# A change to a kernel

A Trainium2 kernel in raw Bass. Each change is traced through the code before it is run; then its result is given, and at the end why.

## The inputs

From the reference program:

~~~python
D_MODEL = 1024
BATCH = 1
SEQ = 512
DEPTH = 2
N_META = 16
MLA_HEADS = 8
Q_LORA = 384
KV_LORA = 256
QK_NOPE = 64
QK_ROPE = 32
V_HEAD = 64
ROPE_THETA = 10000.0
Q_BLOCK = 128
HG_HEADS = 4
HG_KDIM = 128
HG_VDIM = 128
HG_CHUNK = 64
D_FF = 2816
EPS = 1e-6
NEG_BIG = -1e30
F_MIN = 1e-20
MLA_WIDTH = MLA_HEADS * V_HEAD
HG_FWIDTH = HG_HEADS * HG_KDIM
HG_WIDTH = HG_HEADS * HG_VDIM
IN_SPLITS = (Q_LORA, KV_LORA, QK_ROPE, HG_FWIDTH, HG_FWIDTH, HG_WIDTH, HG_WIDTH, D_MODEL, D_MODEL)
D_IN = sum(IN_SPLITS)
DEPTH_2 = 1
SSM_WIDTH = D_MODEL // 2
SSM_GROUP = 16
SSM_GROUPS = SSM_WIDTH // SSM_GROUP
SSM_STATE = 64
N_HEADS = 8
HEAD_DIM = 64
ATTN_WIDTH = N_HEADS * HEAD_DIM
KV_DIM = HEAD_DIM
IDX_HEADS = 4
IDX_DIM = 64
INDEX_TOPK = 256
N_BRANCH = 2
D_FF_2 = -(-8 * D_MODEL // (3 * 256)) * 256
RMS_EPS = 1e-6
DT_MIN = 1e-3
DT_MAX = 1e-1
IN_SIZES = (SSM_WIDTH, ATTN_WIDTH, KV_DIM, KV_DIM, IDX_HEADS * IDX_DIM, IDX_DIM, IDX_HEADS, N_BRANCH * D_MODEL)
def setup_inputs(seed=0):
    out = dict(first_inputs(seed))
    for name, value in second_inputs(seed + 1).items():
        if name != "x":
            out[name + "_2"] = value
    return out
def setup_inputs(seed=0):
    import zlib
    import numpy as np
    out = dict(_drawn_inputs(seed))
    spreads = {}
    factors = {'ffn1_norm': 3.308,
     'mix_norm': 3.058,
     'q_norm': 8.0,
     'kv_norm': 8.0,
     'hg_lb_raw': 2.827,
     'hg_norm': 4.759,
     'ffn2_norm': 3.972,
     'norm1_g_2': 4.723,
     'A_re_2': 64.0,
     'A_im_2': 36.392,
     'log_dt_2': 36.976,
     'B_re_2': 51.296,
     'B_im_2': 51.168,
     'C_re_2': 51.352,
     'C_im_2': 51.816,
     'b_glu_2': 44.317,
     'q_norm_g_2': 8.0,
     'k_norm_g_2': 8.0,
     'idx_k_norm_g_2': 7.672,
     'norm2_g_2': 3.569}
    for name, (base, spread) in spreads.items():
        noise = np.random.default_rng([zlib.crc32(name.encode()), seed]).standard_normal(out[name].shape)
        drawn = base * np.exp(spread * noise) if base else spread * noise
        out[name] = __import__('jax').numpy.asarray(drawn.astype(out[name].dtype))
    for name, factor in factors.items():
        out[name] = (out[name] * factor).astype(out[name].dtype)
    return out
~~~

## The kernel

This version passes the check below. Parts that the changes do not touch are left out, as marked.

~~~python
from contextlib import ExitStack
import itertools
import numpy as np
import concourse.bass as bass
from concourse import mybir
F32 = mybir.dt.float32
F32R = mybir.dt.float32r
I32 = mybir.dt.int32
ALU = mybir.AluOpType
ACT = mybir.ActivationFunctionType
AX = mybir.AxisListType.X
P = 128
D = 1024
KD = D // P
N_META, SEQ = 16, 512
T1 = N_META + SEQ
DEPTH = 2
EPS = 1e-6
HEADS = 8
# ... lines 20 to 23 left out
HG = 4
DFF = 2816
FT = DFF // P
SEGS = (8, 8, 6)
GRP, STATE, PCH = 32, 64, 16
CH = 8
# ... lines 30 to 41 left out
U_WO = U_PROJ + 16
U_F2 = U_WO + KD
# ... lines 44 to 46 left out
U_IN2 = 0
U_GATE2 = 13
U_GLU = U_GATE2 + 16
U_PROJ2 = U_GLU + 4
# ... lines 51 to 57 left out
SPL, PAIRS = 4, 2
AHEAD = 3
TT1 = [(0, 16)] + [(16 + 128 * i, 128) for i in range(4)]
TT2 = [(128 * i, 128) for i in range(4)]
C_ID, C_CAUSAL, C_ROT, C_SWAP, C_BD, C_ONES = (128 * i for i in range(6))
# ... lines 63 to 67 left out
C_PH = C_KIDX + CH + 1
C_EPS = C_PH + 6
NCONST = C_EPS + 4
V_GAIN = 0
V_LAYER = 72
V_D, V_BG, V_QG, V_KG, V_IG = 92, 96, 100, 101, 102
NVEC = 104
# ... lines 75 to 88 left out
def build(nc, a, out):
    with ExitStack() as ctx:
# ... lines 91 to 97 left out
        hT = at("hT", [P, KD, T1])
        xh = at("xh", [P, KD, T1], F32R)
        xl = at("xl", [P, KD, T1], F32R)
# ... lines 101 to 106 left out
        ah = at("ah", [P, KD, T1], F32R)
        al = at("al", [P, KD, T1], F32R)
        HK = at("HK", [P, HG, T1], F32, oa)
        HQ = at("HQ", [P, HG, T1], F32, oa + 4 * T1 * 4)
        HF = at("HF", [P, HG, T1], F32, oa + 8 * T1 * 4)
# ... lines 112 to 114 left out
        rstd = at("rstd", [P, T1])
        con = at("con", [P, NCONST])
        vec = at("vec", [P, NVEC])
        s5v = at("s5v", [P, NS5])
        lpar = at("lpar", [P, DEPTH, 14])
        pcur = at("pcur", [P, 14])
        gcur = at("gcur", [P, 4 * KD])
        nmx = at("nmx", [P, 48])
# ... lines 123 to 129 left out
        rstd2 = at("rstd2", [P, SEQ])
# ... lines 131 to 137 left out
        R = at("R", [P, 13120])
# ... lines 139 to 142 left out
        ident, causal, rotm, swap, bd64, ones = (cc(o) for o in (C_ID, C_CAUSAL, C_ROT, C_SWAP, C_BD, C_ONES))
        eps = con[:, C_EPS:C_EPS + 4]
        mask_i = con[:, C_MASK:C_MASK + 1024].bitcast(I32).rearrange("p (l t) -> p l t", l=8)
        pair = [ctx.enter_context(nc.psum_tensor(f"pair{i}", [P, 2, 512], F32)) for i in range(PAIRS)]
        aux45 = ctx.enter_context(nc.psum_tensor("aux45", [P, 2, 512], F32))
        aux67 = ctx.enter_context(nc.psum_tensor("aux67", [P, 2, 512], F32))
        sb = [pair[i][:, 1, :] for i in range(2)]
        bank = [aux45[:, 0, :], aux45[:, 1, :], aux67[:, 0, :], aux67[:, 1, :]]
# ... lines 151 to 153 left out
        S = {n: ctx.enter_context(nc.semaphore(n)) for n in ("apart warm s5v_in gate_sig gates_in split_hi split_done gemm_done evacuated norm_act x_ready ss_done rms_done rstd_ok "
                  "silu_done a_done ahi_done a_ready sig_done m_done mhi_done m_ready consts_in params_in "
                  "dve_step act_step cur_ok rot_done rope_ready rope_copied vt_done vt_copied "
                  "hg_act s5_pre kd_ready lv_done merged_lv kq_ready kht_done kht_copied ds_done s_ready o_done o_evac "
# ... lines 158 to 164 stand in the diff
        def landed(l, k, i=0):
            return ((B2 // SPL + k // SPL if l is None else l * (LAYER // SPL) + k // SPL) + i + 1) * 16
        def U(l, k, i=0):
            return (B2 + k if l is None else l * LAYER + k) + i * 4
        def apart(eng):
            eng.sem_inc(S["apart"], 1)
        def halves(ap, th):
            return ap.rearrange("p (a t) -> p a t", a=2)
# ... lines 173 to 176 left out
        def tm(i, n=T1):
            return tmp[:, i * T1:i * T1 + n]
        GS, US, A32, SG, SQ, SQA = range(6)
        SQ2 = (SQ, GS)
        ROPED = (SQ, SQA, A32)
        HSQ, HRMS = (SQ, SQA), (GS, SG)
        MB = (A32, US)
        NORMS = 5
        TILES = KD + KQ + KKV + KD + KD
# ... lines 186 to 189 left out
        oT = R[:, 11008:13120].rearrange("p (j t) -> p j t", j=4)
# ... lines 191 to 202 left out
        uT = R[:, 0:2048].rearrange("p (j t) -> p j t", j=4)
        q2 = R[:, 2048:4096].rearrange("p (j t) -> p j t", j=4)
        kk2 = R[:, 4096:4608]
        vtk = R[:, 4608:5120].rearrange("p (c v) -> p c v", c=4)
        vw = R[:, 5120:5632]
        qi2 = R[:, 5632:6656].rearrange("p (j t) -> p j t", j=2)
        ki2 = R[:, 6656:7168]
# ... lines 210 to 220 left out
        WT = S5P[:, 1152:2176].rearrange("p (g r) -> p g r", g=8)
        TO = S5P[:, 2176:3200].rearrange("p (g r) -> p g r", g=8)
# ... lines 223 to 228 stand in the diff
        relb = [ybuf, z_out]
# ... lines 230 to 232 left out
        gates2 = gat[:, 0:2 * KD * SEQ].rearrange("p (m t) -> p m t", t=SEQ)
# ... lines 234 to 256 left out
            return (N_META, SEQ) if l == DEPTH - 1 else (0, T1)
# ... lines 258 to 272 stand in the diff
        class Attn:
# ... lines 274 to 292 left out
        at2 = Attn(TT2, "dsa", (aux45[:, 0:1, :], aux45[:, 1:2, :]))
# ... lines 294 to 315 left out
            def ffn(l, ub, gate, up, down, up0, hold=False):
                f0, k = 0, ub
                for nf in SEGS:
                    with sp.Fori(0, nf // 2) as i:
                        for j in range(2):
                            load(l, k + 2 * j, cols(gate, l, 0, KD, (f0 + j) * P + i * (2 * P)), KD, i)
                            if hold and f0 == j == 0:
                                sp.wait_ge(h_in[3], 16)
                            load(l, k + 2 * j + 1, cols(up, l, 0, KD, up0 + (f0 + j) * P + i * (2 * P)), KD, i)
                    k += 2 * nf
                    with sp.Fori(0, KD // 4) as i:
                        for j in range(4):
                            load(l, k + j, cols(down, l, f0, nf, j * P + i * (4 * P)), nf, i)
                    k += KD
                    f0 += nf
# ... lines 331 to 361 left out
        def _(pool):
            pool.sem_inc(S["gemm_done"], SPL)
            pool.sem_inc(S["evacuated"], PAIRS)
            def split(l, k, kt, i=0):
                n = kt * P
                pool.wait_ge(S["split_hi"], U(l, k, i) + 1)
                nc.gpsimd.tensor_tensor(wl[:, k % SPL, 0:n], raw[:, k % SPL, 0:n], wh[:, k % SPL, 0:n].bitcast(F32),
                                        ALU.subtract).then_inc(S["split_done"], 1)
            def run(l, k, kts, turns):
# ... lines 371 to 380 stand in the diff
                ffn(l, U_F1)
# ... lines 382 to 386 left out
                run(l, U_HG, [KD] * 4, 4)
# ... lines 388 to 405 stand in the diff
                            tabs[0] += 1
                            pool.wait_ge(S["tab_ok"], tabs[0])
                        else:
# ... lines 409 to 435 stand in the diff
            run(None, U_WO2, [KD] * 4, 2)
            ffn(None, U_F3)
        @block.tensor
        def _(pe):
            def gemm(l, k, kt, xs, th, i=0, ready=None, t0=0, sums=None, part=None, alone=False):
# ... lines 441 to 471 left out
                if part[-1] == kt - 1:
# ... lines 473 to 479 stand in the diff
                mm.then_inc(S["ss_done"], 1)
            def ffn(l, ub, fi, x0, T, nrm):
# ... lines 482 to 505 left out
            def wo(l, ub, th, m0):
                with pe.Fori(0, KD // 4) as i:
# ... lines 508 to 514 stand in the diff
                    i, h = A.at(n)
                    st, sz = tt[i]
                    K = st + sz
# ... lines 518 to 569 left out
                for n in range(A.n):
# ... lines 571 to 579 left out
# ... lines 580 to 586 stand in the diff
# ... lines 587 to 693 left out
            x2 = KD + DEPTH * TILES
            th = SEQ // 2
            def norm2(j):
                pe.wait_ge(S["n2_sq"], j + 1)
# ... lines 698 to 703 stand in the diff
                pe.wait_ge(S["n2_done"], 1)
# ... lines 705 to 717 left out
            def responses(b):
# ... lines 719 to 722 left out
                mm.then_inc(S["mk_done"], 1)
# ... lines 724 to 730 stand in the diff
                    pe.wait_ge(S["evacuated"], U(None, U_IN2 + VW) + 1 + PAIRS)
# ... lines 732 to 741 left out
# ... lines 742 to 751 stand in the diff
# ... lines 752 to 773 left out
# ... lines 774 to 780 stand in the diff
                        xs = (xh, xl)
                    elif k < U_PROJ2:
                        xs = (ah, al)
                        pe.wait_ge(S["gl_ready"], kk + 1)
                    else:
                        xs = (ah[:, 4:8, :], al[:, 4:8, :])
                        pe.wait_ge(S["yo_ready"], DEPTH * 8 + kk + 1)
                    gemm(None, k, kt, xs, th, part=(kk,))
# ... lines 789 to 795 stand in the diff
        @block.scalar
        def _(act):
# ... lines 798 to 805 left out
            def ahead(l, k, i=0, turns=1):
                kts = KT2 if l is None else KT1 + KT1[:AHEAD]
                if k + AHEAD < len(kts):
                    first = 0 if turns > 1 else 4 * i if isinstance(i, int) else 0
                    n = {kts[k + AHEAD + first + 4 * t] for t in range(turns)}
                    assert len(n) == 1
                    hi(l, k + AHEAD, i, P * n.pop())
# ... lines 813 to 815 left out
            def rms(n, T, width, dst, pa=aux45, e=0, f=1.0):
                act.wait_ge(S["ss_done"], n + 1)
                nc.scalar.activation(halves(dst[:, 0:T], T), pa[:, :, 0:T // 2], ACT.Sqrt, scale=1.0 / (width * f * f),
                                     bias=eps[:, e:e + 1]).then_inc(S["rms_done"], 1)
            def units(l, k, n):
                with act.Fori(0, n // 4) as i:
                    for j in range(4):
                        ahead(l, k + j, i, n // 4)
# ... lines 824 to 831 stand in the diff
                            act.wait_ge(S["evacuated"], U(l, k + 2 * j, i) + 1 + PAIRS)
                            nc.scalar.activation(tm(SG, T), tm(GS, T), ACT.Silu).then_inc(S["silu_done"], 1)
                            ahead(l, k + 2 * j, i, turns)
                            act.wait_ge(S["a_done"], n + 1)
                            nc.scalar.activation(ah[:, bass.ds(j + i * 2, 1), 0:T].rearrange("p o t -> p (o t)"), tm(A32, T),
                                                 ACT.Copy).then_inc(S["ahi_done"], 1)
                            ahead(l, k + 2 * j + 1, i, turns)
                    peel = nf != KD
                    with act.Fori(0, nf // 2 - peel) as i:
# ... lines 841 to 865 stand in the diff
                    ahead(l, ub + m)
# ... lines 867 to 888 left out
            def v_copies(dst, base):
# ... lines 890 to 896 stand in the diff
                    st, sz = tt[i]
                    K = st + sz
                    act.wait_ge(sm["max_done"], n + 1)
                    if n >= 2:
                        act.wait_ge(sm["pt_done"], rounds_until(A, n - 2))
                    if K > 512:
# ... lines 903 to 909 stand in the diff
# ... lines 910 to 925 left out
            for l in range(DEPTH):
# ... lines 927 to 1003 left out
# ... lines 1004 to 1026 stand in the diff
            nc.scalar.activation(rstd2[:, :], rstd2[:, :], ACT.Sqrt, scale=1.0 / D, bias=eps[:, 3:4]).then_inc(S["rms_done"], 1)
            def gates(g0, g1):
                for g in range(g0, g1):
                    gate(None, U_GATE2, g, SEQ, DEPTH)
# ... lines 1031 to 1035 left out
            def rms2(j):
# ... lines 1037 to 1045 stand in the diff
                nc.scalar.activation(tm(SG, SEQ).rearrange("p (j c) -> p j c", j=CH), uT[:, j, :].rearrange("p (c j) -> p j c", j=CH),
# ... lines 1047 to 1077 left out
            for j in range(13):
# ... lines 1079 to 1096 left out
                if j == 9:
# ... lines 1098 to 1110 stand in the diff
                for k in range(CH):
                    act.dma_start(yscr[b * P:(b + 1) * P].rearrange("(g c) j n -> c g j n", c=PCH)[:, :, k, :],
                                  ybuf[k * PCH:(k + 1) * PCH, :].rearrange("p (g c) -> p g c", g=8)).then_inc(S["y_out"], 16)
            for b in range(4):
# ... lines 1115 to 1122 left out
                if b < 3:
# ... lines 1124 to 1130 stand in the diff
                    for j in range(4):
# ... lines 1132 to 1153 left out
                if 0 <= j < 4:
                    act.wait_ge(S["gl_in"], 4 + j + 1)
# ... lines 1156 to 1162 stand in the diff
                nc.scalar.activation(ah[:, j, 0:SEQ], oT[:, j, 0:SEQ], ACT.Copy).then_inc(S["oth"], 1)
# ... lines 1164 to 1168 left out
        def _(dve):
# ... lines 1170 to 1173 left out
                v.tensor_tensor(halves(dst, th), psum_pair(0 if alone else k, th), halves(scale, th), ALU.mult).then_inc(S["evacuated"], 1)
            def evac_tanh(k, dst, gate):
                dve.wait_ge(S["gemm_done"], U(None, k) + 1 + SPL)
                v.scalar_tensor_tensor(dst, gate, 1.0, psum_pair(k, SEQ // 2).rearrange("p a t -> p (a t)"), ALU.add, ALU.mult).then_inc(S["evacuated"], 1)
# ... lines 1178 to 1183 left out
                return v.scalar_tensor_tensor(lo, src, gain, hi.bitcast(F32), ALU.mult, ALU.subtract).then_inc(S["x_ready"], 1)
            def inv_rms(n, T, dst, count=None):
                dve.wait_ge(S["rms_done"], n + 1)
                v.reciprocal(dst[:, 0:T], dst[:, 0:T]).then_inc(S["rstd_ok"], 1)
                dve.wait_ge(S["rstd_ok"], n + 1 if count is None else count)
            def add_residual(l, k, m, factor, T, i=0):
                dve.wait_ge(S["gemm_done"], U(l, k, i) + 1 + SPL)
# ... lines 1191 to 1210 stand in the diff
                            evac(l, k + 2 * j, tm(GS, T), rstd[:, 0:T], th, i)
# ... lines 1212 to 1216 left out
                            fsl = bass.ds(j + i * 2, 1)
# ... lines 1218 to 1226 stand in the diff
                    else:
# ... lines 1228 to 1238 left out
            def merged(l, ub, gates, T, m0):
# ... lines 1240 to 1242 left out
                for m in range(KD):
# ... lines 1244 to 1251 left out
                    v.tensor_tensor(buf, buf, gates[:, m, :], ALU.add).then_inc(S["m_done"], 1)
# ... lines 1253 to 1259 stand in the diff
                    i, h = A.at(n)
                    st, sz = tt[i]
# ... lines 1262 to 1268 stand in the diff
                    chunks = A.chunks[n]
# ... lines 1270 to 1295 left out
                for n in range(A.n):
# ... lines 1297 to 1303 left out
                    if n >= 1 and (n - 1) % HEADS == HEADS - 1:
                        normalise(A.at(n - 1)[0])
# ... lines 1306 to 1311 stand in the diff
            for m in range(KD):
# ... lines 1313 to 1497 left out
            def discretise():
# ... lines 1499 to 1507 stand in the diff
                step(v.tensor_scalar(th8, th8, 1.0 / (2 * np.pi), None, ALU.mult))
                v.tensor_tensor(MG[:, :, :], art.unsqueeze(2).broadcast_to([P, GRP, CH + 1]), kidx, ALU.mult).then_inc(S["s5_pre"], 1)
                yield
# ... lines 1511 to 1519 stand in the diff
                for n in range(4):
# ... lines 1521 to 1526 left out
# ... lines 1527 to 1533 stand in the diff
# ... lines 1534 to 1538 left out
                for n, (dst, x1, x2, op) in enumerate(((Dr, Br, Bi, ALU.subtract), (Di, Bi, Br, ALU.add))):
                    step(v.tensor_tensor(b_t, x2, cib, ALU.mult))
                    step(v.tensor_tensor(dst, x1, crb, ALU.mult))
                    ins = v.tensor_tensor(dst, dst, b_t, op)
                    if n == 0:
                        step(ins)
# ... lines 1545 to 1564 stand in the diff
            dve.wait_ge(S["f_var"], 1)
            v.tensor_tensor(halves(rstd2[:, :], th), aux67[:, :, 0:th], halves(rstd2[:, :], th), ALU.add).then_inc(S["f_var"], 1)
            dve.wait_ge(S["rms_done"], n2 + 1)
            v.reciprocal(rstd2[:, :], rstd2[:, :]).then_inc(S["rstd_ok"], 1)
            dve.wait_ge(S["rstd_ok"], n2)
# ... lines 1570 to 1577 stand in the diff
                v.scalar_tensor_tensor(t, t, vec[:, g:g + 1], tm(US, SEQ), ALU.mult, ALU.mult).then_inc(S["n2_done"], 1)
                dve.wait_ge(S["n2_done"], j + 1)
            def gates(g0, g1):
                for g in range(g0, g1):
                    gate(None, U_GATE2, g, SEQ, DEPTH, rstd2[:, :])
# ... lines 1583 to 1588 left out
                    v.tensor_scalar(negm[i], relb[n % 2][:, 0:K], w, None, ALU.mult).then_inc(S["rel_used"], 1)
                else:
                    v.scalar_tensor_tensor(negm[i], relb[n % 2][:, 0:K], w, negm[i], ALU.mult, ALU.add).then_inc(S["rel_used"], 1)
# ... lines 1592 to 1600 left out
                    v.tensor_scalar(negq[i], negm[i], TAKEN * 0.5, NEG, ALU.is_gt, ALU.mult).then_inc(S["negm_ok"], 1)
            selection = select()
            def pick(n):
                for _ in range(n):
                    next(selection, None)
# ... lines 1606 to 1616 left out
            for j in range(13):
# ... lines 1618 to 1628 left out
                    v.tensor_copy(negq[0], causal).then_inc(S["negm_ok"], 1)
                if j == K2 + 2:
                    norm2(1)
# ... lines 1632 to 1647 stand in the diff
                v.tensor_tensor(x1t, bank[0], tmp[:, 0:512], ALU.mult)
# ... lines 1649 to 1658 left out
                v.tensor_tensor(S65[:, :, 1:NCH + 1], x1t.rearrange("p (g c) -> p g c", g=8), x2t.rearrange("p (g c) -> p g c", g=8),
                                ALU.subtract).then_inc(S["st_ok"], 1)
# ... lines 1661 to 1669 stand in the diff
                    if k < U_GLU:
                        gates(k - U_GATE2, k - U_GATE2 + 1)
                    elif k < U_PROJ2:
                        dve.wait_ge(S["gemm_done"], U(None, k) + 1 + SPL)
                        v.tensor_copy(halves(glu[k - U_GLU], th), psum_pair(k, th)).then_inc(S["evacuated"], 1)
                    else:
                        if k == U_PROJ2:
                            dve.wait_ge(S["gates_in"], DEPTH * 16 + 16)
                        gated(None, k, k - U_PROJ2, gates2, SEQ)
# ... lines 1679 to 1690 stand in the diff
# ... lines 1691 to 1700 left out
                if PROJ_AT - 4 <= n < PROJ_AT:
# ... lines 1702 to 1708 stand in the diff
# ... lines 1709 to 1759 left out
    u, q2, k2, v2, qi, ki, wi, gates = np.split(w, np.cumsum([512, 512, 64, 64, 256, 64, 4]), axis=1)
# ... lines 1761 to 1787 left out
~~~

## The check

Each version is built for the chip and then run in the instruction-level simulator with its race detector on. The run must end, and the outputs must be finite and agree with the reference within bounds. A version can fail by a data race, a semaphore race, a deadlock, NaN or inf, wrong values, a read of memory that it has not written, or a refusal by the build. The simulator fills memory that was never written with NaN and refuses most reads of bytes that still belong to an earlier tile.

## Change 1, to the kernel above

~~~diff
--- before.py
+++ after.py
@@ -158,7 +158,7 @@
                   "hgsq hgss hgrms yb_in ybhi yo_ready oth "
                   "u_perm u_out u_in s5_par tab_ok wt_done wt_copied mk_done mk_copied toep_in x_done z_ok zs_done st_ok "
                   "y_done y_sb y_out y_in gl_in gl_act gl_sig gl_hi gl_ready "
-                  "n2_sq n2_ss n2_rms n2_inv n2_done f_var pool_step coef_ok rel_done is_done rel_used negm_ok stored").split()}
+                  "sq_act sq_ok n2_sq n2_ss n2_rms n2_inv n2_done f_var pool_step coef_ok rel_done is_done rel_used negm_ok rq_ok stored").split()}
         uscr = nc.dram_tensor("u_scratch", [SEQ, CH, NCH], F32, kind="Internal").ap()
         yscr = nc.dram_tensor("y_scratch", [SEQ, CH, NCH], F32, kind="Internal").ap()
         gscr = nc.dram_tensor("gate_scratch", [2 * KD, P, T1], F32, kind="Internal").ap()
@@ -223,6 +223,7 @@
         MK = S5P[0:PCH, 3200:4224].rearrange("p (g r) -> p g r", g=8)
         S65 = S5P[:, 4224:4744].rearrange("p (g c) -> p g c", g=8)
         Uc = S5P[:, 4744:6792].rearrange("p (g c) -> p g c", g=GRP)
+        rq = s5v[:, 0:HEADS * len(TT2)]
         yT = R[:, 7168:9216].rearrange("p (j t) -> p j t", j=4)
         glu = [R[:, o:o + 512] for o in (9216, 9728, 10240, 5120)]
         z_out = tmp[:, 2624:3136]
@@ -258,15 +259,19 @@
         IN2 = (10, 11, 12, 9, 8, 0, 1, 2, 3, 4, 5, 6, 7)
         KI, VW, K2, U0, Q0 = 2, 3, 4, 5, 9
         EARLY = 2
-        LATE = EARLY + 8
-        MORE2 = [(U_GATE2 + g, KD) for g in range(LATE, 16)] + [(U_GLU + j, 4) for j in range(4)] + [(U_PROJ2 + m, 4) for m in range(KD)]
+        LATE = EARLY + 7
+        MORE2 = [(U_GATE2 + g, KD) for g in range(LATE, 16)] + [(U_GLU + j, 4) for j in range(4)] + [(U_PROJ2 + m, 4) for m in range(KD - 2)]
         GELU_AT, GLU_AT, PROJ_AT = 9, 14, 24
         def slices2(n):
+            if n == 0:
+                return 8, 3
             if n == GELU_AT + 1:
                 return 6, 3
             if n < GLU_AT:
                 return 2, 1
-            return (2, 2) if n < GLU_AT + 4 or n >= PROJ_AT else (0, 0)
+            if n < GLU_AT + 4:
+                return 2, 2
+            return (2, 1) if n >= PROJ_AT else (0, 0)
         pbuf = [tmp[:, i * T1:(i + 1) * T1] for i in range(2)]
         ptbuf = [tmp[:, 2 * T1 + i * 640:2 * T1 + (i + 1) * 640].rearrange("p (c t) -> p c t", c=5) for i in range(2)]
         osb = tmp[:, 2336:2848]
@@ -371,10 +376,15 @@
                 with pool.Fori(0, turns) as i:
                     for j in range(4):
                         split(l, k + j, kts[j], i)
-            def ffn(l, ub):
+            def ffn(l, ub, beside=None):
                 k = ub
-                for nf in SEGS:
-                    run(l, k, [KD] * 4, nf // 2)
+                for g, nf in enumerate(SEGS):
+                    if beside is not None and g == len(SEGS) - 1:
+                        for j in range(2 * nf):
+                            split(l, k + j, KD)
+                            next(beside, None)
+                    else:
+                        run(l, k, [KD] * 4, nf // 2)
                     run(l, k + 2 * nf, [nf] * 4, KD // 4)
                     k += 2 * nf + KD
             for l in range(DEPTH):
@@ -388,18 +398,25 @@
                 run(l, U_GATE, [KD] * 4, 4)
                 run(l, U_PROJ, [4] * 4, 4)
                 run(l, U_WO, [KD] * 4, 2)
-                ffn(l, U_F2)
+                if l < DEPTH - 1:
+                    ffn(l, U_F2)
             pstep = Seq(pool, S["pool_step"])
             def tables(b):
+                if b == 0:
+                    pool.wait_ge(S["coef_ok"], 1)
                 for tab, na, nb, xr, xi, kn in ((WW[b % 2], 0, 1, Dr, Di, CH), (EE[b % 2], 2, 3, Cr, Ci, CH + 1)):
+                    if b >= 2:
+                        pool.wait_ge(S["mk_done" if kn == CH else "y_done"], b - 1)
                     for g0, n in ((0, 8),) if kn == CH else ((0, 4), (4, 4)):
                         sh = [P, n, kn, PCH]
                         gs = slice(8 * b + g0, 8 * b + g0 + n)
                         part, t = tab[:, g0:g0 + n], bt[:, 0:n * kn * PCH].rearrange("p (g k c) -> p g k c", g=n, k=kn)
                         pstep(nc.gpsimd.tensor_tensor(t, PT[:, nb, gs, 0:kn].unsqueeze(3).broadcast_to(sh),
                                                       xi[:, gs, :].unsqueeze(2).broadcast_to(sh), ALU.mult))
+                        yield
                         pstep(nc.gpsimd.tensor_tensor(part, PT[:, na, gs, 0:kn].unsqueeze(3).broadcast_to(sh),
                                                       xr[:, gs, :].unsqueeze(2).broadcast_to(sh), ALU.mult))
+                        yield
                         add = nc.gpsimd.tensor_tensor(part, part, t, ALU.add)
                         if g0 + n == 8:
                             add.then_inc(S["tab_ok"], 1)
@@ -409,27 +426,28 @@
                             pstep(add)
                         yield
             tabs = [0]
-            ahead_of = {0: tables(0), 1: tables(1)}
+            tab = [tables(b) for b in range(4)]
+            ffn(DEPTH - 1, U_F2, tab[0])
+            for _ in tab[0]:
+                pass
+            def more(b, n):
+                for _ in range(n):
+                    next(tab[b], None)
             for j in range(13):
                 split(None, U_IN2 + j, KD)
-                if j == 1:
-                    pool.wait_ge(S["coef_ok"], 1)
-                if 1 <= j < 4:
-                    next(ahead_of[0])
-                if j in (6, 8, 10):
-                    next(ahead_of[1])
-            for _ in itertools.chain(ahead_of[0], ahead_of[1]):
-                pass
-            for g in range(EARLY):
+                if j >= 1:
+                    more(1, 1)
+            for g in range(EARLY + 3):
                 split(None, U_GATE2 + g, KD)
-            for b in range(4):
-                split(None, U_GATE2 + EARLY + 2 * b, KD)
-                split(None, U_GATE2 + EARLY + 2 * b + 1, KD)
-                if b < 2:
-                    pool.wait_ge(S["y_done"], b + 1)
-                    for _ in tables(b + 2):
-                        pass
-            for g in range(LATE, 16):
+                if g < 3:
+                    more(2, 1)
+            more(2, 3)
+            split(None, U_GATE2 + EARLY + 3, KD)
+            more(2, 4)
+            split(None, U_GATE2 + EARLY + 4, KD)
+            more(3, 9)
+            assert tabs[0] == 8
+            for g in range(EARLY + 5, 16):
                 split(None, U_GATE2 + g, KD)
             run(None, U_GLU, [4] * 4, 1)
             run(None, U_PROJ2, [4] * 4, 4)
@@ -473,7 +491,10 @@
                     mm.then_inc(S["gemm_done"], 1)
             def norm_sum(t, T, pa=aux45, sq=SQA):
                 pe.wait_ge(S["consts_in"], 16)
-                pe.wait_ge(S["x_ready"], t)
+                if t is None:
+                    pe.wait_ge(S["sq_ok"], KD)
+                else:
+                    pe.wait_ge(S["x_ready"], t)
                 for h in range(2):
                     mm = nc.tensor.matmul(pa[:, h, 0:T // 2], ones, tm(sq)[:, h * (T // 2):(h + 1) * (T // 2)],
                                           start=True, stop=True)
@@ -508,7 +529,7 @@
                     for j in range(4):
                         gemm(l, ub + j, KD, (mh, ml), th, i,
                              ready=(lambda kk: (S["m_ready"], m0 + kk + 1)) if j == 0 else None)
-            def attention(A, lhs_q, rhs_k, v_of, mask_of, between=None, after=None):
+            def attention(A, lhs_q, rhs_k, v_of, mask_of, between=None, after=None, tail=None):
                 tt, sm = A.tt, A.sem
                 ctr = {"r": 0}
                 def scores(n):
@@ -580,7 +601,11 @@
                     if n >= 2 and (n - 2) % HEADS == HEADS - 1:
                         turn_out(A.at(n - 2)[0])
                 values(A.n - 1)
+                if tail is not None:
+                    tail(0)
                 turn_out(len(tt) - 1)
+                if tail is not None:
+                    tail(1)
             def v_turns(src, base):
                 for i, (st, sz) in enumerate(TT1):
                     r = base + i
@@ -698,6 +723,14 @@
                 if j >= 1:
                     pe.wait_ge(S["n2_rms"], j)
                 nc.tensor.matmul(bank[2], bd64, tm(SQ, SEQ), start=True, stop=True).then_inc(S["n2_ss"], 1)
+            def q_sums(j):
+                pe.wait_ge(S["n2_sq"], j + 3)
+                if j == 0:
+                    pe.wait_ge(S["n2_rms"], 2)
+                for i, (st, sz) in enumerate(TT2):
+                    c = HEADS * i + 2 * j
+                    mm = nc.tensor.matmul(bank[2][:, c:c + 2], tm(SQ, SEQ)[:, st:st + sz], bd64[:, 0:P:64], start=True, stop=True)
+                mm.then_inc(S["n2_ss"], 1)
             def index_scores(n):
                 i, h = n // 4 + 1, n % 4
                 st, sz = TT2[i]
@@ -724,7 +757,7 @@
             for j in range(13 + EARLY):
                 gemm(None, U_IN2 + j, KD, (xh, xl), th,
                      ready=(lambda kk: (S["x_ready"], x2 - KD + kk + 1)) if j == 0 else None,
-                     sums=((x2, SEQ), (x2, SEQ, aux67, A32)) if j == 0 else None)
+                     sums=((None, SEQ), (None, SEQ, aux67, A32)) if j == 0 else None)
                 if j == KI + 1:
                     norm2(0)
                 if j == VW + 1:
@@ -742,10 +775,11 @@
                 if j == 9:
                     responses(0)
                 if Q0 + 1 <= j < Q0 + 5:
-                    norm2(j - Q0 + 1)
+                    q_sums(j - Q0 - 1)
             pe.wait_ge(S["rel_done"], 12)
             pe.wait_ge(S["vt_copied"], DEPTH * 10 + 1)
-            pe.wait_ge(S["n2_done"], 6)
+            pe.wait_ge(S["n2_done"], 2)
+            pe.wait_ge(S["evacuated"], U(None, U_IN2 + 12) + 1 + PAIRS)
             def gate2(g):
                 gemm(None, U_GATE2 + g, KD, (xh, xl), th)
             for b in range(4):
@@ -774,7 +808,7 @@
                 mm.then_inc(S["y_done"], 1)
                 if b < 3:
                     responses(b + 1)
-                gate2(EARLY + 2 * b + 1)
+                    gate2(EARLY + 2 * b + 1)
             def more2(n, slot):
                 for k, kt, kk in PLAN2.parts[n][slot]:
                     if k < U_GLU:
@@ -789,7 +823,8 @@
             pe.wait_ge(S["y_sb"], 4)
             attention(at2, lambda h, st, sz: q2[64 * (h % 2):64 * (h % 2) + 64, h // 2, st:st + sz],
                       lambda h, c0, c1: kk2[64 * (h % 2):64 * (h % 2) + 64, c0:c1],
-                      lambda x, kn, h: vtk[0:kn, x, 0:64], mask2, lambda n: more2(n, 0), lambda n: more2(n, 1))
+                      lambda x, kn, h: vtk[0:kn, x, 0:64], mask2, lambda n: more2(n, 0), lambda n: more2(n, 1),
+                      lambda x: gemm(None, U_PROJ2 + KD - 2 + x, 4, (ah[:, 4:8, :], al[:, 4:8, :]), th))
             proj(None, U_PROJ2 + KD, (ah[:, 0:4, :], al[:, 0:4, :]), th, DEPTH * 8 + 4)
             wo(None, U_WO2, th, DEPTH * KD)
             ffn(None, U_F3, 2 * DEPTH, x2, SEQ, x2 + KD)
@@ -824,8 +859,6 @@
             def ffn(l, ub, fi, T, nrm, gain, last, hook=None):
                 k, f0 = ub, 0
                 for g, nf in enumerate(SEGS):
-                    if hook is not None:
-                        hook(2 * g)
                     def turn(i, turns, k=k, f0=f0):
                         for j in range(2):
                             n = fi * FT + f0 + j + i * 2
@@ -841,25 +874,35 @@
                         turn(i, nf // 2 - peel)
                     if peel:
                         turn(nf // 2 - 1, 1)
-                    if hook is not None:
-                        hook(2 * g + 1)
                     k += 2 * nf
                     if g == len(SEGS) - 1:
                         last(l, k, nrm, gain, T)
+                    elif hook is not None:
+                        for m in range(KD):
+                            ahead(l, k + m)
+                            hook(g, m)
                     else:
                         units(l, k, KD)
                     k += KD
                     f0 += nf
-            def residual(l, ub, nrm, gain, T, twice=False):
+            def residual(l, ub, nrm, gain, T):
                 for m in range(KD):
                     act.wait_ge(S["evacuated"], U(l, ub + m) + 1 + PAIRS)
-                    if twice:
-                        nc.scalar.activation(tm(SG, T), hT[:, m, T1 - T:T1], ACT.Square, scale=vec[:, V_GAIN + 48 + m:V_GAIN + 49 + m])
                     prep(hT[:, m, T1 - T:T1], gain(m), xh[:, m, 0:T], T)
                     ahead(l, ub + m)
-                if twice:
-                    act.wait_ge(S["ss_done"], nrm + 1)
-                    nc.scalar.activation(halves(rstd2[:, :], T), aux45[:, :, 0:T // 2], ACT.Copy, scale=EPS).then_inc(S["f_var"], 1)
+                rms(nrm, T, D, rstd)
+            def residual_twice(l, ub, nrm, gain, T):
+                for m in range(KD):
+                    act.wait_ge(S["evacuated"], U(l, ub + m) + 1 + PAIRS)
+                    hm = hT[:, m, T1 - T:T1]
+                    nc.scalar.activation(xh[:, m, 0:T], hm, ACT.Copy, scale=gain(m)).then_inc(S["norm_act"], 1)
+                    if m >= 2:
+                        act.wait_ge(S["sq_ok"], m - 1)
+                    nc.scalar.activation(tm(SQ2[m % 2], T), hm, ACT.Square)
+                    nc.scalar.activation(tm((SG, US)[m % 2], T), hm, ACT.Square, scale=vec[:, V_GAIN + 48 + m:V_GAIN + 49 + m]).then_inc(S["sq_act"], 1)
+                    ahead(l, ub + m)
+                act.wait_ge(S["ss_done"], nrm + 1)
+                nc.scalar.activation(halves(rstd2[:, :], T), aux45[:, :, 0:T // 2], ACT.Copy, scale=EPS).then_inc(S["f_var"], 1)
                 rms(nrm, T, D, rstd)
             def store(l, ub, nrm, gain, T):
                 for m in range(KD):
@@ -890,7 +933,7 @@
                 for i, (st, sz) in enumerate(TT1):
                     act.wait_ge(S["vt_done"], base + i + 1)
                     nc.scalar.activation(dst[0:sz, i, :], bank[2 + i % 2][0:sz, :], ACT.Copy).then_inc(S["vt_copied"], 1)
-            def attention(A, between=None):
+            def attention(A, between=None, scale=None):
                 tt, sm = A.tt, A.sem
                 for n in range(A.n):
                     i, h = A.at(n)
@@ -903,7 +946,7 @@
                         src, dst = A.score(n)[0:sz, :, 0:K // 2], pbuf[n % 2][0:sz, 0:K].rearrange("p (a t) -> p a t", a=2)
                     else:
                         src, dst = A.score(n)[0:sz, 0, 0:K], pbuf[n % 2][0:sz, 0:K]
-                    nc.scalar.activation(dst, src, ACT.Exp, bias=nmx[0:sz, n:n + 1],
+                    nc.scalar.activation(dst, src, ACT.Exp, bias=nmx[0:sz, n:n + 1], scale=1.0 if scale is None else scale[0:sz, n:n + 1],
                                          accum_out=rsum[0:sz, i % 2, h:h + 1]).then_inc(sm["p_done"], 1)
                     if between is not None:
                         between(n)
@@ -1004,23 +1047,22 @@
                 residual(l, U_WO, nb + 3, lambda m: gcur[:, 2 * KD + m:2 * KD + m + 1], T)
                 if l < DEPTH - 1:
                     ffn(l, U_F2, l * 2 + 1, T, nb + 4, lambda m: gcur[:, 3 * KD + m:3 * KD + m + 1], residual)
-            def s5_tables(n):
-                if n == 0:
+            def s5_tables(g, m):
+                if (g, m) == (0, 0):
                     for dst, name in ((Br, "B_re"), (Bi, "B_im"), (Cr, "C_re"), (Ci, "C_im")):
                         act.dma_start(dst.rearrange("p g c -> p (g c)"), a[name]).then_inc(S["s5_par"], 16)
-                if n == 1:
                     act.wait_ge(S["s5v_in"], 16)
                     nc.scalar.activation(s5c[:, 0, :], s5v[:, 2 * GRP:3 * GRP], ACT.Exp).then_inc(S["act_step"], 1)
-                if n == 3:
+                if (g, m) == (0, 7):
                     act.wait_ge(S["s5_pre"], 1)
                     nc.scalar.activation(MG[:, :, :], MG[:, :, :], ACT.Exp).then_inc(S["act_step"], 1)
-                if n == 4:
+                if (g, m) == (1, 4):
                     act.wait_ge(S["s5_pre"], 2)
                     nc.scalar.activation(PT.rearrange("p n g k -> p (n g k)"), ANG, ACT.Sin, scale=TWO_PI_IN).then_inc(S["act_step"], 1)
                     nc.scalar.activation(s5c[:, 3:5, :], s5c[:, 3:5, :], ACT.Sin).then_inc(S["act_step"], 1)
             l = DEPTH - 1
             ffn(l, U_F2, l * 2 + 1, SEQ, 5 * l + 5, lambda m: gcur[:, 3 * KD + m:3 * KD + m + 1],
-                lambda l, ub, nrm, gain, T: residual(l, ub, nrm, gain, T, True), s5_tables)
+                residual_twice, s5_tables)
             n2 = 1 + DEPTH * NORMS
             X2 = KD + DEPTH * TILES
             act.wait_ge(S["f_var"], 2)
@@ -1037,9 +1079,7 @@
                 act.wait_ge(S["n2_ss"], j + 1)
                 if j >= 1:
                     act.wait_ge(S["n2_inv"], j)
-                q = j >= 2
-                nc.scalar.activation(tm(GS, SEQ), bank[2], ACT.Sqrt, scale=1.0 if q else 1.0 / 64,
-                                     bias=eps[:, 2:3] if q else eps[:, 0:1]).then_inc(S["n2_rms"], 1)
+                nc.scalar.activation(tm(GS, SEQ), bank[2], ACT.Sqrt, scale=1.0 / 64, bias=eps[:, 0:1]).then_inc(S["n2_rms"], 1)
             def permute(j):
                 if j >= 1:
                     act.wait_ge(S["u_out"], 16 * j)
@@ -1098,13 +1138,12 @@
                     responses(0)
                 if j >= Q0:
                     square2(j - Q0 + 2)
-                if j >= Q0 + 1:
-                    rms2(j - Q0 + 1)
                 if j == U0 + 5:
                     act.wait_ge(S["u_out"], 64)
                     for k in range(CH):
                         act.dma_start(Uc[k * PCH:(k + 1) * PCH, :, :], uscr.rearrange("(g c) j n -> c g j n", c=PCH)[:, :, CH - 1 - k, :]).then_inc(S["u_in"], 16)
-            rms2(5)
+            act.wait_ge(S["n2_ss"], 6)
+            nc.scalar.activation(rq, bank[2][:, 0:32], ACT.Sqrt, bias=eps[:, 2:3]).then_inc(S["n2_rms"], 1)
             gates(0, EARLY)
             angles(0)
             def y_out(b):
@@ -1124,7 +1163,8 @@
                     responses(b + 1)
                     angles(b + 1)
                 y_out(b)
-                gates(EARLY + 2 * b + 1, EARLY + 2 * b + 2)
+                if b < 3:
+                    gates(EARLY + 2 * b + 1, EARLY + 2 * b + 2)
             def s5_out(n):
                 if n == 2:
                     act.wait_ge(S["y_out"], 16 * CH * 4)
@@ -1156,7 +1196,8 @@
                     nc.scalar.activation(ah[:, 4 + j, 0:SEQ], glu[j], ACT.Copy, scale=0.5).then_inc(S["gl_hi"], 1)
                 if PROJ_AT + 1 <= n < PROJ_AT + KD:
                     ahead(None, U_PROJ2 + n - PROJ_AT - 1)
-            attention(at2, s5_out)
+            act.wait_ge(S["rq_ok"], 1)
+            attention(at2, s5_out, rq)
             ahead(None, U_PROJ2 + KD - 1)
             act.wait_ge(at2.sem["pt_copied"], at2.n + at2.groups)
             for j in range(4):
@@ -1191,20 +1232,33 @@
                 hm = hT[:, m, T1 - T:T1] if isinstance(m, int) else hT[:, bass.ds(m, 1), T1 - T:T1].rearrange("p o t -> p (o t)")
                 v.scalar_tensor_tensor(halves(hm, T // 2), psum_pair(k, T // 2), factor, halves(hm, T // 2),
                                        ALU.mult, ALU.add).then_inc(S["evacuated"], 1)
-            def residual(l, ub, factor, t0, nrm, gain, T, each=None):
+            def residual(l, ub, factor, t0, nrm, gain, T):
                 for m in range(KD):
                     add_residual(l, ub + m, m, factor, T)
-                    if each is not None:
-                        each(m)
                     prep(t0 + m, hT[:, m, T1 - T:T1], gain(m), xh[:, m, 0:T], xl[:, m, 0:T], T, m == 0)
-                if each is None:
-                    inv_rms(nrm, T, rstd)
+                inv_rms(nrm, T, rstd)
+            def residual_twice(l, ub, factor, t0, gain, T):
+                def tile(m):
+                    dve.wait_ge(S["norm_act"], t0 + m + 1)
+                    v.scalar_tensor_tensor(xl[:, m, 0:T], hT[:, m, T1 - T:T1], gain(m), xh[:, m, 0:T].bitcast(F32), ALU.mult, ALU.subtract).then_inc(S["x_ready"], 1)
+                    dve.wait_ge(S["sq_act"], m + 1)
+                    if m >= 1:
+                        dve.wait_ge(S["sq_ok"], m)
+                    for dst, sq in ((SQA, SQ2[m % 2]), (A32, (SG, US)[m % 2])):
+                        if m == 0:
+                            ins = v.tensor_copy(tm(dst, T), tm(sq, T))
+                        else:
+                            ins = v.tensor_tensor(tm(dst, T), tm(dst, T), tm(sq, T), ALU.add)
+                    ins.then_inc(S["sq_ok"], 1)
+                for m in range(KD):
+                    add_residual(l, ub + m, m, factor, T)
+                    if m >= 1:
+                        tile(m - 1)
+                tile(KD - 1)
             def ffn(l, ub, fi, T, factor, last, hook=None):
                 k, f0, th = ub, 0, T // 2
                 apart(dve)
                 for g, nf in enumerate(SEGS):
-                    if hook is not None:
-                        hook(2 * g)
                     with dve.Fori(0, nf // 2) as i:
                         for j in range(2):
                             n = fi * FT + f0 + j + i * 2
@@ -1218,9 +1272,11 @@
                             v.tensor_tensor(al[:, fsl, 0:T].rearrange("p o t -> p (o t)"), tm(A32, T),
                                             ah[:, fsl, 0:T].rearrange("p o t -> p (o t)").bitcast(F32), ALU.subtract).then_inc(S["a_ready"], 1)
                     k += 2 * nf
-                    if hook is not None:
-                        hook(2 * g + 1)
-                    if g < len(SEGS) - 1:
+                    if g < len(SEGS) - 1 and hook is not None:
+                        for m in range(KD):
+                            add_residual(l, k + m, m, factor, T)
+                            hook(g, m)
+                    elif g < len(SEGS) - 1:
                         with dve.Fori(0, KD // 4) as i:
                             for j in range(4):
                                 add_residual(l, k + j, i * 4 + j, factor, T, i)
@@ -1253,7 +1309,7 @@
                     if m >= 1:
                         lo(m - 1)
                 lo(KD - 1)
-            def attention(A, out_to, between=None, before=None):
+            def attention(A, out_to, between=None, before=None, scale=None, tail=None):
                 tt, sm = A.tt, A.sem
                 ctr = {"r": 0}
                 def row_max(n):
@@ -1262,7 +1318,11 @@
                     K = st + sz
                     dve.wait_ge(sm["s_done"], n + 1)
                     src = A.score(n)[0:sz, :, 0:K // 2] if K > 512 else A.score(n)[0:sz, 0, 0:K]
-                    v.tensor_reduce(nmx[0:sz, n:n + 1], src, mybir.AxisListType.XY if K > 512 else AX, ALU.max, negate=True).then_inc(sm["max_done"], 1)
+                    top = v.tensor_reduce(nmx[0:sz, n:n + 1], src, mybir.AxisListType.XY if K > 512 else AX, ALU.max, negate=True)
+                    if scale is not None:
+                        step(top)
+                        top = v.tensor_tensor(nmx[0:sz, n:n + 1], nmx[0:sz, n:n + 1], scale[0:sz, n:n + 1], ALU.mult)
+                    top.then_inc(sm["max_done"], 1)
                 def copies(n):
                     i, h = A.at(n)
                     st, sz = tt[i]
@@ -1306,6 +1366,8 @@
                     if n >= 2 and (n - 2) % HEADS == HEADS - 1:
                         copy_out(A.at(n - 2)[0])
                 normalise(len(tt) - 1)
+                if tail is not None:
+                    tail(0)
                 copy_out(len(tt) - 1)
             v.memset(nmx[:, 0:1], 1.0).then_inc(S["warm"], 1)
             dve.wait_ge(S["params_in"], 16)
@@ -1499,9 +1561,11 @@
                 dve.wait_ge(S["s5v_in"], 16)
                 dve.wait_ge(S["act_step"], 2)
                 v.tensor_scalar(hbg, vec[:, V_BG:V_BG + 4], 0.5, None, ALU.mult)
+                v.tensor_tensor(vec[:, V_KG:V_KG + 1], vec[:, V_KG:V_KG + 1], vec[:, V_QG:V_QG + 1], ALU.mult)
                 step(v.tensor_tensor(art, ar, dt_, ALU.mult))
                 step(v.tensor_tensor(thr, ai, dt_, ALU.mult))
                 step(reduce_angle(thr, c0_))
+                yield
                 step(v.tensor_scalar(thn, thr, 1.0 / (2 * np.pi), None, ALU.mult))
                 step(v.tensor_scalar(th8, thr, float(CH), None, ALU.mult))
                 step(reduce_angle(th8, c0_))
@@ -1511,9 +1575,11 @@
                 step(v.tensor_scalar(cth, thr, float(np.pi / 2), None, ALU.add))
                 step(v.tensor_copy(sth, thr))
                 step(reduce_angle(s5c[:, 3:5, :], s5c[:, 5:7, :]))
+                yield
                 step(v.tensor_tensor(ang4[:, 0], thn.unsqueeze(2).broadcast_to([P, GRP, CH + 1]), kidx, ALU.mult))
                 for n in (1, 2, 3, 0):
                     step(v.tensor_scalar(ang4[:, n], ang4[:, 0], con[:, C_PH + n:C_PH + n + 1], None, ALU.add))
+                yield
                 turns(ANG, ang_t).then_inc(S["s5_pre"], 1)
                 yield
                 dve.wait_ge(S["act_step"], 5)
@@ -1527,7 +1593,6 @@
                 step(v.tensor_tensor(c1_, ai, ai, ALU.mult))
                 step(v.tensor_tensor(den, c0_, c1_, ALU.add))
                 step(v.reciprocal(den, den))
-                yield
                 for dst, (x1, y1), (x2, y2), op in ((cr, (nr, ar), (abi, ai), ALU.add), (ci, (abi, ar), (nr, ai), ALU.subtract)):
                     step(v.tensor_tensor(c0_, x1, y1, ALU.mult))
                     step(v.tensor_tensor(c1_, x2, y2, ALU.mult))
@@ -1545,20 +1610,15 @@
                         yield
                 ins.then_inc(S["coef_ok"], 1)
             pieces = discretise()
-            def s5_tables(n):
-                if n in (2, 3, 5):
+            def s5_tables(g, m):
+                if (g, m) in ((0, 3), (0, 4), (0, 6), (0, 7), (1, 1), (1, 5), (1, 6), (1, 7)):
                     next(pieces)
-            def both(m):
-                dve.wait_ge(S["norm_act"], X2 - KD + m + 1)
-                if m == 0:
-                    v.tensor_copy(tm(A32, SEQ), tm(SG, SEQ))
-                else:
-                    v.tensor_tensor(tm(A32, SEQ), tm(A32, SEQ), tm(SG, SEQ), ALU.add)
-                if 1 <= m < 5:
+                if (g, m) == (1, 7):
                     next(pieces, None)
             l = DEPTH - 1
             ffn(l, U_F2, l * 2 + 1, SEQ, 0.5,
-                lambda k: residual(l, k, 0.5, X2 - KD, n2 - 1, lambda m: gcur[:, 3 * KD + m:3 * KD + m + 1], SEQ, both), s5_tables)
+                lambda k: residual_twice(l, k, 0.5, X2 - KD, lambda m: gcur[:, 3 * KD + m:3 * KD + m + 1], SEQ), s5_tables)
+            assert next(pieces, None) is None
             dve.wait_ge(S["coef_ok"], 1)
             rstd1 = rstd[:, 0:SEQ]
             dve.wait_ge(S["ss_done"], n2 + 1)
@@ -1570,8 +1630,7 @@
             u_q = [uT[:, j, :] for j in range(4)] + [q2[:, j, :] for j in range(4)] + [kk2, vw, qi2[:, 0, :], qi2[:, 1, :], ki2]
             dsts = [u_q[j] for j in IN2]
             def norm2(j):
-                t = (ki2, kk2, q2[:, 0, :], q2[:, 1, :], q2[:, 2, :], q2[:, 3, :])[j]
-                g = (V_IG, V_KG, V_QG, V_QG, V_QG, V_QG)[j]
+                t, g = ((ki2, V_IG), (kk2, V_KG))[j]
                 dve.wait_ge(S["n2_rms"], j + 1)
                 v.reciprocal(tm(US, SEQ), tm(GS, SEQ)).then_inc(S["n2_inv"], 1)
                 dve.wait_ge(S["n2_inv"], j + 1)
@@ -1632,16 +1691,16 @@
                 if 6 <= j < 12:
                     index_score(2 * (j - 6))
                     index_score(2 * (j - 6) + 1)
-                if 8 <= j < 11:
-                    pick(2)
-                if j >= Q0 + 2:
-                    norm2(j - Q0)
-            norm2(4)
+                if j >= 8:
+                    pick(3 if j >= 12 else 2)
             gates(0, 1)
-            norm2(5)
+            dve.wait_ge(S["n2_rms"], 3)
+            v.reciprocal(rq, rq).then_inc(S["rq_ok"], 1)
+            dve.wait_ge(S["rq_ok"], 1)
+            pick(2)
             gates(1, EARLY)
             angles(0)
-            pick(4)
+            pick(1)
             for b in range(4):
                 dve.wait_ge(S["act_step"], 6 + b)
                 dve.wait_ge(S["x_done"], b + 1)
@@ -1661,9 +1720,11 @@
                 dve.wait_ge(S["st_ok"], b + 1)
                 if b < 3:
                     angles(b + 1)
-                pick(2)
-                gates(EARLY + 2 * b + 1, EARLY + 2 * b + 2)
-                pick(4)
+                    pick(3)
+                    gates(EARLY + 2 * b + 1, EARLY + 2 * b + 2)
+                    pick(1)
+                else:
+                    pick(2)
             def more2(n, slot):
                 for q in PLAN2.ends(n, slot):
                     k = MORE2[q][0]
@@ -1679,12 +1740,11 @@
             def s5_out(n):
                 more2(n, 1)
                 pick(1)
-                if GELU_AT - 2 <= n < GELU_AT:
-                    if n == GELU_AT - 2:
-                        dve.wait_ge(S["y_in"], 64)
-                    for j in range(2 * (n - GELU_AT + 2), 2 * (n - GELU_AT + 2) + 2):
-                        uv = uT[:, j, :].rearrange("p (c j) -> p j c", j=CH)
-                        v.scalar_tensor_tensor(uv, uv, vec[:, V_D + j:V_D + j + 1], yT[:, j, :].rearrange("p (j c) -> p j c", j=CH),
+                j = n - GELU_AT + 4
+                if 0 <= j < 4:
+                    dve.wait_ge(S["y_in"], 64)
+                    uv = uT[:, j, :].rearrange("p (c j) -> p j c", j=CH)
+                    v.scalar_tensor_tensor(uv, uv, vec[:, V_D + j:V_D + j + 1], yT[:, j, :].rearrange("p (j c) -> p j c", j=CH),
                                                ALU.mult, ALU.add).then_inc(S["gl_in"], 1)
                 if GELU_AT + 1 <= n < GELU_AT + 3:
                     for j in range(2 * (n - GELU_AT - 1), 2 * (n - GELU_AT - 1) + 2):
@@ -1702,7 +1762,11 @@
                     for m in range(2 * (n - PROJ_AT + 4), 2 * (n - PROJ_AT + 4) + 2):
                         hm = hT[:, m, N_META:T1]
                         v.scalar_tensor_tensor(hm, hm, vec[:, V_GAIN + 48 + m:V_GAIN + 49 + m], rstd1, ALU.mult, ALU.mult)
-            attention(at2, oT, s5_out, lambda n: more2(n, 0))
+            def proj_evac(x):
+                k = U_PROJ2 + KD - 2 + x
+                evac_tanh(k, gates2[:, KD - 2 + x, :], gates2[:, KD - 2 + x, :])
+            attention(at2, oT, s5_out, lambda n: more2(n, 0), rq, proj_evac)
+            proj_evac(1)
             for j in range(4):
                 dve.wait_ge(S["oth"], DEPTH * 4 + j + 1)
                 v.tensor_tensor(al[:, j, 0:SEQ], oT[:, j, 0:SEQ], ah[:, j, 0:SEQ].bitcast(F32), ALU.subtract).then_inc(S["yo_ready"], 1)
~~~

### Trace

1. The hunks, in order.
 - Semaphores `sq_act`, `sq_ok`, `rq_ok` are added. `rq = s5v[:, 0:32]` is new.
 - `LATE` becomes 9, `MORE2` loses two projection units, and `slices2` changes.
 - Pool: the last layer's FFN runs beside `tables(0)`, and the table schedule is redone.
 - PE: `norm_sum(None)`, `tail`, `q_sums`, and fewer gates in block 3.
 - ACT: `residual_twice`, `scale=` on Exp, `s5_tables(g, m)`, and one `rq` square root.
 - DVE: `residual_twice`, scaled row maximum, `V_KG *= V_QG`, new yields, changed `pick` counts, GELU input one tile per head, and `proj_evac`.

2. Slice plan. `MORE2` holds 7 gates of 8 slices (56), 4 GLU units of 4 (16) and 6 projections of 4 (24). Heads give n=0: 11; n=1..9: 27; n=10: 9; n=11..13: 9, a total of 56. n=14..17 give 16. n=24..31 give 8*3=24. The plan fills exactly, and gates end before `GLU_AT`.

3. Can ACT's `ahead(None, U_PROJ2 + n - 25)` stall with this plan? Projection q ends at slice 4q+3: P0 n=25, P1 n=26, P2 n=27, P3 n=29, P4 n=30, P5 n=31 slot 1. If `ahead(Pm)` fills the slot of P(m-1), then n=29 needs P3 (n=29), n=30 needs P4 (n=30), n=31 needs P5 (n=31). These are tighter than before, but ACT has already given `p_done` for that head, and no printed PE wait in the same head needs ACT's next action. P6's high part comes from `ahead(P3)` at n=28, P7's from `ahead(P4)` at n=29. No cycle shows.

4. Tail. PE runs `values(31)`, P6, `turn_out(3)`, P7. DVE runs `normalise(3)`, P6 evacuation, `copy_out(3)`, P7 evacuation. The orders agree. P6 needs P4 evacuated and P7 needs P5 evacuated, both done in the head loop. The result goes to `gates2[:, 6]` and `gates2[:, 7]`, which `merged` adds later on DVE.

5. Pool tables. One generator yields 3 times for WW and 6 for EE, 9 in all. `tables(0)` gets 12 calls beside the last segment (2*6 units). Its first call waits `coef_ok` after one split of segment 3. DVE produces it at (1,7), in segment 2's down part, whose splits were issued earlier, so no cycle. `tables(1)` gets 12 calls. `tables(2)` gets 3, 3, 4 and `tables(3)` gets 9. `tabs[0]` reaches 2*4=8, satisfying the assertion.

6. Does Pool block with splits still owed? Before the EE part of `tables(2)` it waits `y_done` 1, with gates 0..4 split; PE needs gates 0, 1, 2 before that. Gate 3 follows. Then gates 5 and 6 are split, and `tables(3)` waits `mk_done` 2 and `y_done` 2; PE uses gates 3 and 4 before `y_done` 2, gate 5 after, and reaches gate 6 in block 2. `responses(3)` then needs `tab_ok` 8, which comes. `range(7, 16)` continues without gap. Reuse of WW[0] waits `mk_done` 1; the readers within `responses` are left out, but PE matmuls finish in order, so one on that last matmul covers any before it. Reuse of EE[0] waits `y_done` 1.

7. Generator `discretise`. There are 8 hook calls plus one extra at (1,7): 9. The old calls were 3+4=7 and had to finish it, since DVE then waits `coef_ok`. Three yields are added and one removed, so at most 8 yields remain and the ninth call ends it; the asserted tenth gives None. `s5_pre` 1 comes at DVE (0,4) and ACT takes it at (0,7). `s5_pre` 2 comes at DVE (1,1), ACT at (1,4). DVE's wait on `act_step` 5 is at (1,5), after ACT's (1,4). Acyclic.

8. `residual_twice`. ACT m=0 writes SQ and SG, m=1 writes GS and US, m=2 waits `sq_ok` 1, which DVE gives after tile 0 read SQ and SG. m=7 waits 6. DVE tile m waits `sq_act` m+1 and `sq_ok` m, so its accumulation into SQA and A32 is ordered; one increment on the second operation covers both on in-order DVE. Earlier FFN users of GS, US, SG and A32 precede `evacuated` of the down unit. PE sums wait `sq_ok` 8, final. `x_ready` and `norm_act` still rise once per tile.

9. Query norm. `q_sums(j)` takes 128 tokens as stationary, `bd64[:, 0:P:64]` as two moving columns, and writes column 8i+2j, so `rq[:, 8i+h]` is indexed by `n`. `eps[:, 2:3]` with scale 1 is the old query form. `V_QG` moves onto the key through `V_KG`. `nmx` is negated and multiplied by the same positive factor after `step(top)`. Each start flag clears bits and not data in the bank, as the Trainium skill's PSUM page states, so the 32 columns survive. The mask is scaled too; NEG's value is left out.

10. Does ACT overwrite `tm(SQ)` while `q_sums` reads it, now that `rms2(2..5)` is gone? In the old order at j=10, `square2(3)` came before `rms2(2)`, so the wait on `n2_ss` 3 had to stand in `square2` itself. That wait remains.

11. Is `bank[2]` read by ACT before PE rewrites it? PE no longer waits for the last root. In block 0, the state product is read from `bank[0]`; later products into `bank[2]` need `z_ok` 1, which DVE gives after `act_step` 6, issued by ACT after the `rq` root. The remaining bank choices are left out. `q_sums(0)` itself waits `n2_rms` 2.

12. `rq` overlays the first S5 vector group. DVE's reads of it end before `coef_ok`, and the root needs `n2_ss` 6, far behind. DVE's reciprocal waits `n2_rms` 3, and ACT waits `rq_ok` before Exp. q2 is final at evacuation; PE waits `evacuated` of unit 12.

13. Picks before attention fall from 34 to 28, one per head following. Could DVE wait for a score whose mask it still owes? Tile 0 holds at most 128 keys and needs only the causal mask; tiles 1 and 2 start at n=8 and n=16, giving some 8 and some 16 further picks. The generator's length is left out. GELU inputs run at n=5..8, after ACT's `y_in` transfer at n=2.

14. Weighing. The riskiest accesses are the early Pool tables beside the FFN, closed against parameters by `coef_ok` though their addresses are left out, and the `bank[2]` reuse, closed by `z_ok` behind `act_step`. Every count checked closes, and no printed line yields a fault. A pass is the forecast, with the hidden overlays and the selection schedule as residual risk.

Verdict before the run: it passes the check (chance of passing: 75 in 100).

### Result

The version passed the check. It also gave the right result on a Trainium2 chip.

## Why change 1 passed

A near version failed with a data race:

~~~text
RaceCondition: Single-core race (core 0)
READ(tmp_63) without proper synchronization with prior op WRITE(tmp_63) which is DVE instruction #1572, but this READ is only synchronized with DVE instructions through #1570.
Prior Instruction I-25179 : DVE TensorCopy wait:S[sq_act]>=1 out=[dt.float32@tmp_63_set+2640:[[3168, 128], [1, 512]]] in=[dt.float32@tmp_63_set+2112:[[3168, 128], [1, 512]]] 
Current Instruction I-25186 : DVE TensorTensor wait:S[sq_act]>=2 out=[dt.float32@tmp_63_set+2640:[[3168, 128], [1, 512]]] in=[dt.float32@tmp_63_set+2640:[[3168, 128], [1, 512]], dt.float32@tmp_63_set:[[3168, 128], [1, 512]]] op=AluOpType.add 
~~~

From that version to this one:

~~~diff
--- before.py
+++ after.py
@@ -1243,4 +1243,6 @@
                     v.scalar_tensor_tensor(xl[:, m, 0:T], hT[:, m, T1 - T:T1], gain(m), xh[:, m, 0:T].bitcast(F32), ALU.mult, ALU.subtract).then_inc(S["x_ready"], 1)
                     dve.wait_ge(S["sq_act"], m + 1)
+                    if m >= 1:
+                        dve.wait_ge(S["sq_ok"], m)
                     for dst, sq in ((SQA, SQ2[m % 2]), (A32, (SG, US)[m % 2])):
                         if m == 0:
~~~

One place that breaks without its wait is the running sum in DVE `residual_twice`. Tile 0 copies a square into `SQA`, and tile 1 adds into that buffer. `if m >= 1: dve.wait_ge(S["sq_ok"], m)` keeps this right, because `sq_ok` rises on the last accumulation of the previous tile.

The near version lacks exactly these two lines. Its message names the pair. I-25179 is the `TensorCopy` under `sq_act` >= 1 that writes offset 2640, which is 5 * 528, or `SQA`. I-25186 is the `TensorTensor` under `sq_act` >= 2 that reads it back. `sq_act` counts ACT's squares, and here the wait on it does not cover DVE's own copy in tile 0. The checker found DVE synchronised only through #1570, while the writer is #1572.

The message supplies the rule: program order on DVE does not order a read after a write for the checker. The Trainium skill's VectorE page also asks for a semaphore there. It adds that one intervening DVE op removed the measured staleness, and here the `A32` copy, the residual addition of tile 2 and the `xl` operation intervene. The page's measurement is therefore milder than the checker's refusal. The near version on a chip: not run.

The trace in hindsight. The forecast was right. Step 8 decided it: tile m waits `sq_ok` m, and the single increment on the second accumulation covers both, which is the wait that the near version lacks. Recounted: 56 + 16 + 24 slices, 9 yields per table, `tabs[0]` = 8, 9 calls of `pieces`, and 34 picks falling to 28 all hold. Step 10 inferred a wait inside the left-out `square2`. Step 11 rested on left-out bank choices, step 14 on left-out table addresses, step 9 on the value of `NEG`, and step 13 on the length of the selection generator. The simulator pass settles those doubts for the checker, and the correct chip result shows no harm in the run made.

To carry over. When a sum is moved into repeated DVE read-modify-writes of one buffer, check that a wait or an explicit drain orders each trip after the previous trip's DVE write; a wait on the producer engine's count does not order them unless that engine had itself waited for that write.
